# A change to a kernel

A Trainium2 kernel in Tile for eight cores. Each change is traced through the code before it is run; then its result is given, and at the end why.

## The inputs

From the reference program:

~~~python
D_MODEL = 2048
BATCH = 1
SEQ = 1024
DEPTH = 1
N_MIXERS = 2
EPS = 1e-6
CONV_WIDTH = 3
CONV_DIM = D_MODEL
GLA_HEADS = 4
GLA_KEY_DIM = D_MODEL // 2
GLA_VAL_DIM = D_MODEL
GLA_HEAD_K = GLA_KEY_DIM // GLA_HEADS
GLA_HEAD_V = GLA_VAL_DIM // GLA_HEADS
GLA_GATE_RANK = 16
GATE_LOGIT_NORMALIZER = 16.0
GLA_CHUNK = 64
GLA_IN_DIM = 2 * GLA_KEY_DIM + 2 * GLA_VAL_DIM + GLA_GATE_RANK
kernel_name = "hybrid_shortconv_gla_interleaved"
_drawn_inputs = setup_float32
def setup_float32(seed: int = 0) -> dict:
    key = jax.random.key(0)
    ks = jax.random.split(key, 16)
    nrm = lambda k, shape, s: jax.random.normal(k, shape, jnp.float32) * s
    return {
        "x": nrm(ks[0], (BATCH, SEQ, D_MODEL), 1.0),
        "norm0_w": 1.0 + nrm(ks[1], (D_MODEL,), 0.02),
        "conv0_w_in": nrm(ks[2], (D_MODEL, 4 * CONV_DIM), D_MODEL ** -0.5),
        "conv0_w_conv": nrm(ks[3], (CONV_DIM, CONV_WIDTH), CONV_WIDTH ** -0.5),
        "conv0_w_out": nrm(ks[4], (CONV_DIM, D_MODEL), CONV_DIM ** -0.5),
        "norm1_w": 1.0 + nrm(ks[5], (D_MODEL,), 0.02),
        "gla1_w_in": nrm(ks[6], (D_MODEL, GLA_IN_DIM), D_MODEL ** -0.5),
        "gla1_w_gk2": nrm(ks[7], (GLA_GATE_RANK, GLA_KEY_DIM), GLA_GATE_RANK ** -0.5),
        "gla1_b_gk2": nrm(ks[8], (GLA_KEY_DIM,), 0.01),
        "gla1_gn_w": 1.0 + nrm(ks[9], (GLA_HEAD_V,), 0.02),
        "gla1_w_out": nrm(ks[10], (GLA_VAL_DIM, D_MODEL), GLA_VAL_DIM ** -0.5),
        "norm_f_w": 1.0 + nrm(ks[11], (D_MODEL,), 0.02),
    }
def setup_float32(seed=0):
    import zlib
    import numpy as np
    out = dict(_drawn_inputs(seed))
    spreads = {}
    factors = {}
    for name, (base, spread) in spreads.items():
        noise = np.random.default_rng([zlib.crc32(name.encode()), seed]).standard_normal(out[name].shape)
        drawn = base * np.exp(spread * noise) if base else spread * noise
        out[name] = __import__('jax').numpy.asarray(drawn.astype(out[name].dtype))
    for name, factor in factors.items():
        out[name] = (out[name] * factor).astype(out[name].dtype)
    return out
def setup_inputs():
    return {k: jnp.asarray(v).astype(jnp.bfloat16) for k, v in setup_float32(0).items()}
~~~

## The kernel

This version passes the check below.

~~~python
import concourse.bass as bass
from concourse import mybir
from concourse.libnrt import (
    PhysicalAddress,
    get_dma_mask_from_physical,
    logical_to_physical_core_id,
)
F32 = mybir.dt.float32
BF16 = mybir.dt.bfloat16
ACT = mybir.ActivationFunctionType
ALU = mybir.AluOpType
AX = mybir.AxisListType
ENG = mybir.EngineType
R = 8
T = 1024
D = 2048
P = 128
KT = D // P
HT = 512
QT = 256
CW = D // R
NW = CW + 2
EPS = 1e-6
RG = [list(range(8))]
ORDER = (3, 1, 2, 0)
K_OUTER = 12
def input_shard_spec():
    eight = ("core_a", "core_b", "hbm")
    return {"conv0_w_out": (None, eight), "conv0_w_conv": (eight, None)}
def kernel(tc, ins, outs):
    nc = tc.nc
    with tc.manual_schedule(engines={ENG.PE, ENG.DVE, ENG.Activation, ENG.Pool, ENG.SP}):
        _body(tc, nc, ins, outs)
def _body(tc, nc, ins, outs):
    x = ins["x"][0]
    w_in = ins["conv0_w_in"]
    w_out = ins["conv0_w_out"]
    w_conv = ins["conv0_w_conv"]
    n0 = ins["norm0_w"]
    nf = ins["norm_f_w"]
    out = outs[0][0]
    pid_act = nc.scalar.partition_id()
    pid = nc.gpsimd.partition_id()
    with (
        tc.sbuf_pool(name="big", bufs=1) as big,
        tc.sbuf_pool(name="wk", bufs=2) as wk,
        tc.psum_pool(name="ps", bufs=8) as ps,
    ):
        n0_t = wk.tile([1, D], BF16, name="ob")
        n0_f = big.tile([P, KT], F32, name="n0_f")
        wc_t = big.tile([P, 2, 3], BF16, name="wc_t")
        wc_f = big.tile([P, 2, 3], F32, name="wc_f")
        nf_b = big.tile([P, CW], BF16, name="nf_b")
        xT = [big.tile([P, KT, HT], BF16, name=f"xT{h}") for h in range(2)]
        wt = big.tile([P, KT, 4, CW], BF16, name="wt")
        wo = big.tile([P, KT, CW], BF16, name="wo")
        x_own = big.tile([P, T // P, CW], BF16, name="x_own")
        ones = big.tile([P, P], F32, name="ones")
        warm = big.tile([P, HT], BF16, name="warm")
        one = big.tile([1, 1], BF16, name="one")
        eps_t = big.tile([P, 1], F32, name="eps_t")
        mhalf = big.tile([P, 1], F32, name="mhalf")
        PIECES = {"A": (0, HT, (0, 1)), "B1": (HT, QT, (0, 1)), "B2a": (HT + QT, QT, (0,)), "B2b": (HT + QT, QT, (1,))}
        y = {n: big.tile([P, len(c), t], BF16, name=f"y{n}") for n, (_, t, c) in PIECES.items()}
        ya = {n: big.tile([P, R, len(c), t], BF16, name=f"ya{n}") for n, (_, t, c) in PIECES.items()}
        NT = T // P
        snd = [big.tile([P, NW], BF16, name=f"snd{t}") for t in range(NT)]
        fin = [big.tile([P, R, NW], BF16, name=f"fin{t}") for t in range(NT)]
        cu = [big.tile([P, 2 + T], F32, name=f"cu{c}") for c in range(2)]
        r_b = big.tile([P, T], F32, name="r_b")
        r2_b = big.tile([P, T], F32, name="r2_b")
        def new():
            return ps.tile([P, HT], F32, name="mm")
        nc.vector.memset(warm[:], 0.0)
        nc.vector.memset(one[:], 1.0)
        nc.vector.memset(eps_t[:], EPS)
        nc.vector.memset(mhalf[:], -0.5)
        nc.vector.memset(ones[:], 1.0 / D)
        for c in range(2):
            nc.vector.memset(cu[c][:, 0:2], 0.0)
        w_g = w_in.rearrange("k (g c) -> k g c", g=4)
        def load_w(eng, p, j):
            eng.dma_start(
                out=wt[:, j, :, :], in_=w_g[j * P : (j + 1) * P, :, bass.ds(p * CW, CW)]
            )
        load_w(nc.scalar, pid_act, 0)
        nc.scalar.dma_start(out=n0_t[:], in_=n0[:].unsqueeze(0))
        load_w(nc.scalar, pid_act, 1)
        for k, n in [(0, 1), (1, 1)] + [(k, 2) for k in range(2, KT, 2)]:
            nc.sync.dma_start_transpose(
                out=xT[0][:, k : k + n, :], in_=x[0:HT, k * P : (k + n) * P]
            )
        for q in range(4):
            nc.sync.dma_start_transpose(
                out=xT[1][:, 4 * q : 4 * q + 4, :], in_=x[HT:T, q * 512 : (q + 1) * 512]
            )
        with nc.allow_non_contiguous_dma(reason="small"):
            nc.sync.dma_start(out=wc_t[:], in_=w_conv.rearrange("(c p) w -> p c w", p=P))
        for j in range(2, KT):
            load_w(nc.gpsimd, pid, j)
        nc.gpsimd.dma_start(out=wo[:], in_=w_out.rearrange("(k p) c -> p k c", p=P))
        nc.gpsimd.dma_start(
            out=x_own[:], in_=x[:, bass.ds(pid * CW, CW)].rearrange("(t p) c -> p t c", p=P)
        )
        nc.gpsimd.dma_start(
            out=nf_b[:], in_=nf[bass.ds(pid * CW, CW)].unsqueeze(0).to_broadcast([P, CW])
        )
        for f in fin:
            nc.gpsimd.memset(f[:].rearrange("p r c -> p (r c)").bitcast(F32), 0.0)
        pw = new()
        for _ in range(5):
            nc.tensor.matmul(pw[:], lhsT=warm[:, 0:P], rhs=warm[:], start=True, stop=True)
        pn = new()
        for k in range(KT):
            nc.tensor.matmul(
                pn[:, k : k + 1], lhsT=n0_t[:, k * P : (k + 1) * P], rhs=one[:], start=True, stop=True
            )
        nc.vector.tensor_copy(n0_f[:], pn[:, 0:KT])
        def scale_w(j):
            nc.vector.tensor_scalar(
                out=wt[:, j, :, :], in0=wt[:, j, :, :], scalar1=n0_f[:, j : j + 1],
                scalar2=None, op0=ALU.mult,
            )
        accs = {}
        def squares(h, ks, eng):
            for k in ks:
                if k == 0:
                    accs[h] = wk.tile([P, HT], F32, name="acc")
                    nc.scalar.activation(accs[h][:], xT[h][:, k, :], ACT.Square)
                else:
                    sq = wk.tile([P, HT], F32, name="sq")
                    nc.scalar.activation(sq[:], xT[h][:, k, :], ACT.Square)
                    eng.tensor_tensor(accs[h][:], accs[h][:], sq[:], op=ALU.add)
        def stats(h):
            st = new()
            nc.tensor.matmul(st[:], lhsT=ones[:], rhs=accs[h][:], start=True, stop=True)
            s = slice(h * HT, (h + 1) * HT)
            nc.vector.tensor_scalar(r2_b[:, s], st[:], EPS, None, op0=ALU.add)
            nc.vector.reciprocal(r2_b[:, s], r2_b[:, s])
            nc.scalar.activation(r_b[:, s], r2_b[:, s], ACT.Sqrt)
        def mm_in(pt, g, c, t0, tn, ks):
            h, o = t0 // HT, t0 % HT
            for k in ks:
                nc.tensor.matmul(
                    pt[:, 0:tn], lhsT=wt[:, k, g, c * P : (c + 1) * P], rhs=xT[h][:, k, o : o + tn],
                    start=(k == 0), stop=(k == KT - 1),
                )
        def mix(pt, c, t0, tn, dst):
            rs, r2s = r_b[:, t0 : t0 + tn], r2_b[:, t0 : t0 + tn]
            def tmp(n):
                return wk.tile([P, HT], F32, name=n)[:, 0:tn]
            zr, szr, cr, v0, v1 = (tmp(n) for n in ("zr", "szr", "cr", "v0", "v1"))
            o = 2 + t0
            nc.vector.tensor_tensor(zr, pt[3][:, 0:tn], rs, op=ALU.mult)
            nc.scalar.activation(zr, zr, ACT.Silu)
            nc.gpsimd.tensor_tensor(szr, zr, rs, op=ALU.mult)
            nc.vector.tensor_tensor(cr, pt[1][:, 0:tn], r2s, op=ALU.mult)
            nc.vector.tensor_tensor(cu[c][:, o : o + tn], pt[2][:, 0:tn], cr, op=ALU.mult)
            nc.scalar.activation(v0, cu[c][:, o - 2 : o - 2 + tn], ACT.Copy, scale=wc_f[:, c, 0:1])
            nc.vector.scalar_tensor_tensor(
                v1, cu[c][:, o - 1 : o - 1 + tn], wc_f[:, c, 1:2], v0, op0=ALU.mult, op1=ALU.add
            )
            nc.vector.scalar_tensor_tensor(
                v1, cu[c][:, o : o + tn], wc_f[:, c, 2:3], v1, op0=ALU.mult, op1=ALU.add
            )
            nc.vector.tensor_tensor(v1, v1, szr, op=ALU.mult)
            for d, lo, n in dst:
                nc.vector.tensor_tensor(d, pt[0][:, lo : lo + n], v1[:, lo : lo + n], op=ALU.mult)
        def group(c, t0, tn, dst):
            pt = {}
            for g in ORDER:
                pt[g] = new()
                mm_in(pt[g], g, c, t0, tn, range(KT))
            mix(pt, c, t0, tn, dst)
        def lhs_y(tt, k):
            r, c = k // 2, k % 2
            if tt < 4:
                return ya["A"][:, r, c, tt * P : (tt + 1) * P]
            if tt < 6:
                return ya["B1"][:, r, c, (tt - 4) * P : (tt - 3) * P]
            return ya["B2b" if c else "B2a"][:, r, 0, (tt - 6) * P : (tt - 5) * P]
        def mm_out(po, tt, ks, first, last):
            for i, k in enumerate(ks):
                nc.tensor.matmul(
                    po[:, 0:CW], lhsT=lhs_y(tt, k), rhs=wo[:, k, :],
                    start=(first and i == 0), stop=(last and i == len(ks) - 1),
                )
        def pre_norm(po, tt):
            s = snd[tt]
            rs = wk.tile([P, CW], F32, name="rs")
            nc.vector.tensor_tensor(rs[:], po[:, 0:CW], x_own[:, tt, :], op=ALU.add)
            junk = wk.tile([P, CW], F32, name="junk")
            ssq = wk.tile([P, 1], F32, name="ssq")
            nc.scalar.activation(junk[:], rs[:], ACT.Square, accum_out=ssq[:])
            nc.vector.tensor_tensor(s[:, 0:CW], rs[:], nf_b[:], op=ALU.mult)
            nc.vector.tensor_copy(s[:, CW : CW + 1], ssq[:])
            nc.vector.tensor_tensor(s[:, CW + 1 : NW], ssq[:], s[:, CW : CW + 1], op=ALU.subtract)
        def finish(tt, late):
            f = fin[tt]
            s1 = wk.tile([P, 1], F32, name="s1")
            nc.vector.tensor_reduce(s1[:], f[:, :, CW:NW], axis=AX.XY, op=ALU.add)
            s2 = wk.tile([P, 1], F32, name="s2")
            s3 = wk.tile([P, 1], F32, name="s3")
            if late:
                nc.scalar.activation(s2[:], s1[:], ACT.Sqrt, scale=1.0 / D, bias=eps_t[:])
                nc.vector.reciprocal(s3[:], s2[:])
            else:
                nc.vector.tensor_scalar(s2[:], s1[:], 1.0 / D, EPS, op0=ALU.mult, op1=ALU.add)
                nc.gpsimd.tensor_tensor(s3[:], s2[:], mhalf[:], op=ALU.pow)
            if tt >= 6:
                ob = wk.tile([P, R, CW], BF16, name="ob")
                o = ob[:]
            else:
                o = f[:, :, 0:CW]
            nc.vector.tensor_scalar(o, f[:, :, 0:CW], s3[:], None, op0=ALU.mult)
            nc.sync.dma_start(
                out=out[tt * P : (tt + 1) * P, :].rearrange("p (r c) -> p r c", r=R), in_=o
            )
        for k in range(KT):
            scale_w(k)
            squares(0, [k], nc.vector)
        nc.vector.tensor_copy(wc_f[:], wc_t[:])
        with tc.collective(
            replica_groups=RG,
            shared_outs=[t[:] for t in ya.values()] + [t[:] for t in fin],
            sems=len(PIECES) + NT,
        ) as cc:
            sem_y = dict(zip(PIECES, cc.sems))
            sem_f = cc.sems[len(PIECES) :]
            def gather_y(n):
                inc = cc.remote_dma_broadcast_einops(
                    ya[n][:], y[n][:], remote_sem=sem_y[n], repeat="R p c t -> S p R c t"
                )
                cc.wait_inc(sem_y[n], inc, acquire=[ya[n][:]])
            def gather_f(tts):
                for arm in tc.SwitchCoreId([ENG.Pool]):
                    me = arm.logical % R
                    phys = [
                        logical_to_physical_core_id(arm.logical - me + q, arm.node_id_4, trn_type="TRN2")
                        for q in range(R)
                    ]
                    masks = [get_dma_mask_from_physical(q, phys[0]) for q in phys]
                    pa = PhysicalAddress.from_phys(phys[0])
                    for tt in tts:
                        cc.remote_dma(
                            fin[tt][:, me, :], snd[tt][:], remote_sem=sem_f[tt],
                            pid=pa.pnc, routing_id=pa.rid, dma_engine_mask=masks[me],
                        )
                    if me == 0:
                        for tt in tts:
                            cc.wait_inc(
                                sem_f[tt], sum(m.bit_count() for m in masks), acquire=[fin[tt][:]]
                            )
            pt = {(g, c): new() for c in range(2) for g in ORDER if (g, c) != (0, 1)}
            for k in range(K_OUTER):
                for (g, c), t in pt.items():
                    mm_in(t, g, c, 0, HT, [k])
            stats(0)
            for (g, c), t in pt.items():
                mm_in(t, g, c, 0, HT, range(K_OUTER, KT))
            squares(1, range(0, 8), nc.gpsimd)
            mix({g: pt[g, 0] for g in range(4)}, 0, 0, HT, [(y["A"][:, 0, :], 0, HT)])
            squares(1, range(8, 16), nc.gpsimd)
            pt[0, 1] = new()
            mm_in(pt[0, 1], 0, 1, 0, HT, range(KT))
            mix({g: pt[g, 1] for g in range(4)}, 1, 0, HT, [(y["A"][:, 1, :], 0, HT)])
            gather_y("A")
            pt = {}
            for g in ORDER:
                pt[g] = new()
                mm_in(pt[g], g, 0, HT, HT, range(KT))
                if g == 1:
                    stats(1)
            mix(pt, 0, HT, HT, [(y["B1"][:, 0, :], 0, QT), (y["B2a"][:, 0, :], QT, QT)])
            gather_y("B2a")
            for tt in range(4):
                po = new()
                mm_out(po, tt, range(KT), True, True)
                pre_norm(po, tt)
            gather_f(range(4))
            group(1, HT, QT, [(y["B1"][:, 1, :], 0, QT)])
            gather_y("B1")
            for tt in range(4):
                finish(tt, False)
            group(1, HT + QT, QT, [(y["B2b"][:, 0, :], 0, QT)])
            gather_y("B2b")
            for tt in (4, 5):
                po = new()
                mm_out(po, tt, range(KT), True, True)
                pre_norm(po, tt)
                gather_f([tt])
            p6, p7 = new(), new()
            mm_out(p6, 6, range(0, KT, 2), True, False)
            mm_out(p7, 7, range(0, KT, 2), True, False)
            finish(4, True)
            mm_out(p6, 6, range(1, KT, 2), False, True)
            pre_norm(p6, 6)
            gather_f([6])
            finish(5, True)
            mm_out(p7, 7, range(1, KT, 2), False, True)
            pre_norm(p7, 7)
            gather_f([7])
            finish(6, True)
            finish(7, True)
~~~

## The check

Each version is built for the chip and then run in the instruction-level simulator with its race detector on. The run must end, and the outputs must be finite and agree with the reference within bounds. A version can fail by a data race, a semaphore race, a deadlock, NaN or inf, wrong values, a read of memory that it has not written, or a refusal by the build. The simulator fills memory that was never written with NaN and refuses most reads of bytes that still belong to an earlier tile. Tile gives a tile its slot at its first write; tiles of one tag take their slots in the order in which the code first writes them, while other ready work may be reordered; a deadlock over slots is found when the kernel is built. The race detector takes semaphore waits and drains, with what follows from them, as order. Queue order serves between TensorE's matmuls and transposes, except in the row-tile case below; on another engine it does not order a compute instruction's write after an earlier compute instruction's read, whatever the distance. It also counts as data races, when nothing orders them, two engines on one PSUM bank and 32-partition quadrant, reads included; two matmuls from different row tiles of one tiling mode into one bank and quadrant; and two Pool instructions in which different Q7 cores both read or both write the same 16 partitions, the cores being counted from each operand's start partition. A wait on an engine's compute instruction covers its earlier compute instructions. Most reads of SBUF or PSUM bytes last written under another tensor's name are refused, padding included.

## Change 1, to the kernel above

~~~diff
--- before.py
+++ after.py
@@ -1,5 +1,6 @@
 import concourse.bass as bass
 from concourse import mybir
+from concourse.masks import make_identity
 from concourse.libnrt import (
     PhysicalAddress,
     get_dma_mask_from_physical,
@@ -39,7 +40,6 @@
     n0 = ins["norm0_w"]
     nf = ins["norm_f_w"]
     out = outs[0][0]
-    pid_act = nc.scalar.partition_id()
     pid = nc.gpsimd.partition_id()
     with (
         tc.sbuf_pool(name="big", bufs=1) as big,
@@ -55,7 +55,8 @@
         wt = big.tile([P, KT, 4, CW], BF16, name="wt")
         wo = big.tile([P, KT, CW], BF16, name="wo")
         x_own = big.tile([P, T // P, CW], BF16, name="x_own")
-        ones = big.tile([P, P], F32, name="ones")
+        ones = big.tile([P, P], BF16, name="ones")
+        ident = big.tile([P, P], BF16, name="ident")
         warm = big.tile([P, HT], BF16, name="warm")
         one = big.tile([1, 1], BF16, name="one")
         eps_t = big.tile([P, 1], F32, name="eps_t")
@@ -83,8 +84,9 @@
             eng.dma_start(
                 out=wt[:, j, :, :], in_=w_g[j * P : (j + 1) * P, :, bass.ds(p * CW, CW)]
             )
+        nc.scalar.dma_start(out=n0_t[:], in_=n0[:].unsqueeze(0))
+        pid_act = nc.scalar.partition_id()
         load_w(nc.scalar, pid_act, 0)
-        nc.scalar.dma_start(out=n0_t[:], in_=n0[:].unsqueeze(0))
         load_w(nc.scalar, pid_act, 1)
         for k, n in [(0, 1), (1, 1)] + [(k, 2) for k in range(2, KT, 2)]:
             nc.sync.dma_start_transpose(
@@ -98,6 +100,9 @@
             nc.sync.dma_start(out=wc_t[:], in_=w_conv.rearrange("(c p) w -> p c w", p=P))
         for j in range(2, KT):
             load_w(nc.gpsimd, pid, j)
+        for f in fin:
+            nc.gpsimd.memset(f[:].rearrange("p r c -> p (r c)").bitcast(F32), 0.0)
+        make_identity(nc, ident[:])
         nc.gpsimd.dma_start(out=wo[:], in_=w_out.rearrange("(k p) c -> p k c", p=P))
         nc.gpsimd.dma_start(
             out=x_own[:], in_=x[:, bass.ds(pid * CW, CW)].rearrange("(t p) c -> p t c", p=P)
@@ -105,16 +110,17 @@
         nc.gpsimd.dma_start(
             out=nf_b[:], in_=nf[bass.ds(pid * CW, CW)].unsqueeze(0).to_broadcast([P, CW])
         )
-        for f in fin:
-            nc.gpsimd.memset(f[:].rearrange("p r c -> p (r c)").bitcast(F32), 0.0)
         pw = new()
-        for _ in range(5):
-            nc.tensor.matmul(pw[:], lhsT=warm[:, 0:P], rhs=warm[:], start=True, stop=True)
+        def warm_up(n):
+            for _ in range(n):
+                nc.tensor.matmul(pw[:], lhsT=warm[:, 0:P], rhs=warm[:], start=True, stop=True)
+        warm_up(6)
         pn = new()
         for k in range(KT):
             nc.tensor.matmul(
                 pn[:, k : k + 1], lhsT=n0_t[:, k * P : (k + 1) * P], rhs=one[:], start=True, stop=True
             )
+        warm_up(4)
         nc.vector.tensor_copy(n0_f[:], pn[:, 0:KT])
         def scale_w(j):
             nc.vector.tensor_scalar(
@@ -122,7 +128,7 @@
                 scalar2=None, op0=ALU.mult,
             )
         accs = {}
-        def squares(h, ks, eng):
+        def squares(h, ks):
             for k in ks:
                 if k == 0:
                     accs[h] = wk.tile([P, HT], F32, name="acc")
@@ -130,7 +136,10 @@
                 else:
                     sq = wk.tile([P, HT], F32, name="sq")
                     nc.scalar.activation(sq[:], xT[h][:, k, :], ACT.Square)
-                    eng.tensor_tensor(accs[h][:], accs[h][:], sq[:], op=ALU.add)
+                    acc = accs[h]
+                    if k == KT - 1:
+                        accs[h] = wk.tile([P, HT], BF16, name="accb")
+                    nc.vector.tensor_tensor(accs[h][:], acc[:], sq[:], op=ALU.add)
         def stats(h):
             st = new()
             nc.tensor.matmul(st[:], lhsT=ones[:], rhs=accs[h][:], start=True, stop=True)
@@ -145,33 +154,45 @@
                     pt[:, 0:tn], lhsT=wt[:, k, g, c * P : (c + 1) * P], rhs=xT[h][:, k, o : o + tn],
                     start=(k == 0), stop=(k == KT - 1),
                 )
-        def mix(pt, c, t0, tn, dst):
-            rs, r2s = r_b[:, t0 : t0 + tn], r2_b[:, t0 : t0 + tn]
-            def tmp(n):
-                return wk.tile([P, HT], F32, name=n)[:, 0:tn]
-            zr, szr, cr, v0, v1 = (tmp(n) for n in ("zr", "szr", "cr", "v0", "v1"))
-            o = 2 + t0
-            nc.vector.tensor_tensor(zr, pt[3][:, 0:tn], rs, op=ALU.mult)
-            nc.scalar.activation(zr, zr, ACT.Silu)
-            nc.gpsimd.tensor_tensor(szr, zr, rs, op=ALU.mult)
-            nc.vector.tensor_tensor(cr, pt[1][:, 0:tn], r2s, op=ALU.mult)
-            nc.vector.tensor_tensor(cu[c][:, o : o + tn], pt[2][:, 0:tn], cr, op=ALU.mult)
-            nc.scalar.activation(v0, cu[c][:, o - 2 : o - 2 + tn], ACT.Copy, scale=wc_f[:, c, 0:1])
-            nc.vector.scalar_tensor_tensor(
-                v1, cu[c][:, o - 1 : o - 1 + tn], wc_f[:, c, 1:2], v0, op0=ALU.mult, op1=ALU.add
-            )
-            nc.vector.scalar_tensor_tensor(
-                v1, cu[c][:, o : o + tn], wc_f[:, c, 2:3], v1, op0=ALU.mult, op1=ALU.add
-            )
-            nc.vector.tensor_tensor(v1, v1, szr, op=ALU.mult)
-            for d, lo, n in dst:
-                nc.vector.tensor_tensor(d, pt[0][:, lo : lo + n], v1[:, lo : lo + n], op=ALU.mult)
-        def group(c, t0, tn, dst):
-            pt = {}
-            for g in ORDER:
-                pt[g] = new()
-                mm_in(pt[g], g, c, t0, tn, range(KT))
-            mix(pt, c, t0, tn, dst)
+        class Mix:
+            def __init__(self, c, t0, tn, dst):
+                self.c, self.t0, self.tn, self.dst = c, t0, tn, dst
+                self.rs, self.r2s = r_b[:, t0 : t0 + tn], r2_b[:, t0 : t0 + tn]
+            def tmp(self, n):
+                return wk.tile([P, HT], F32, name=n)[:, 0 : self.tn]
+            def z(self, p):
+                zr, self.szr = self.tmp("zr"), self.tmp("szr")
+                nc.vector.tensor_tensor(zr, p[:, 0 : self.tn], self.rs, op=ALU.mult)
+                nc.scalar.activation(zr, zr, ACT.Silu)
+                nc.gpsimd.tensor_tensor(self.szr, zr, self.rs, op=ALU.mult)
+            def cc(self, p):
+                self.cr = self.tmp("cr")
+                nc.vector.tensor_tensor(self.cr, p[:, 0 : self.tn], self.r2s, op=ALU.mult)
+            def u(self, p):
+                v0, self.v1 = self.tmp("v0"), self.tmp("v1")
+                c, tn, o = self.c, self.tn, 2 + self.t0
+                v1 = self.v1
+                nc.vector.tensor_tensor(cu[c][:, o : o + tn], p[:, 0:tn], self.cr, op=ALU.mult)
+                nc.scalar.activation(v0, cu[c][:, o - 2 : o - 2 + tn], ACT.Copy, scale=wc_f[:, c, 0:1])
+                nc.vector.scalar_tensor_tensor(
+                    v1, cu[c][:, o - 1 : o - 1 + tn], wc_f[:, c, 1:2], v0, op0=ALU.mult, op1=ALU.add
+                )
+                nc.vector.scalar_tensor_tensor(
+                    v1, cu[c][:, o : o + tn], wc_f[:, c, 2:3], v1, op0=ALU.mult, op1=ALU.add
+                )
+                nc.vector.tensor_tensor(v1, v1, self.szr, op=ALU.mult)
+            def b(self, p):
+                for d, lo, n in self.dst:
+                    nc.vector.tensor_tensor(
+                        d, p[:, lo : lo + n], self.v1[:, lo : lo + n], op=ALU.mult
+                    )
+            def step(self, g, p):
+                (self.b, self.cc, self.u, self.z)[g](p)
+            def gates(self, gs):
+                for g in gs:
+                    p = new()
+                    mm_in(p, g, self.c, self.t0, self.tn, range(KT))
+                    self.step(g, p)
         def lhs_y(tt, k):
             r, c = k // 2, k % 2
             if tt < 4:
@@ -185,40 +206,36 @@
                     po[:, 0:CW], lhsT=lhs_y(tt, k), rhs=wo[:, k, :],
                     start=(first and i == 0), stop=(last and i == len(ks) - 1),
                 )
-        def pre_norm(po, tt):
+        def pre_norm(po, tt, added):
             s = snd[tt]
-            rs = wk.tile([P, CW], F32, name="rs")
-            nc.vector.tensor_tensor(rs[:], po[:, 0:CW], x_own[:, tt, :], op=ALU.add)
-            junk = wk.tile([P, CW], F32, name="junk")
-            ssq = wk.tile([P, 1], F32, name="ssq")
-            nc.scalar.activation(junk[:], rs[:], ACT.Square, accum_out=ssq[:])
-            nc.vector.tensor_tensor(s[:, 0:CW], rs[:], nf_b[:], op=ALU.mult)
-            nc.vector.tensor_copy(s[:, CW : CW + 1], ssq[:])
-            nc.vector.tensor_tensor(s[:, CW + 1 : NW], ssq[:], s[:, CW : CW + 1], op=ALU.subtract)
+            if added:
+                rs = po[:, 0:CW]
+            else:
+                rs = wk.tile([P, CW], F32, name="rs")[:]
+                nc.vector.tensor_tensor(rs, po[:, 0:CW], x_own[:, tt, :], op=ALU.add)
+            junk = wk.tile([P, CW], BF16, name="junk")
+            nc.scalar.activation(junk[:], rs, ACT.Square, accum_out=s[:, CW : CW + 1])
+            nc.vector.tensor_tensor(s[:, 0:CW], rs, nf_b[:], op=ALU.mult)
         def finish(tt, late):
             f = fin[tt]
-            s1 = wk.tile([P, 1], F32, name="s1")
-            nc.vector.tensor_reduce(s1[:], f[:, :, CW:NW], axis=AX.XY, op=ALU.add)
-            s2 = wk.tile([P, 1], F32, name="s2")
-            s3 = wk.tile([P, 1], F32, name="s3")
+            s1, s2, s3 = (wk.tile([P, 1], F32, name=n) for n in ("s1", "s2", "s3"))
+            nc.vector.tensor_reduce(s1[:], f[:, :, CW : CW + 1], axis=AX.XY, op=ALU.add)
             if late:
                 nc.scalar.activation(s2[:], s1[:], ACT.Sqrt, scale=1.0 / D, bias=eps_t[:])
                 nc.vector.reciprocal(s3[:], s2[:])
             else:
                 nc.vector.tensor_scalar(s2[:], s1[:], 1.0 / D, EPS, op0=ALU.mult, op1=ALU.add)
                 nc.gpsimd.tensor_tensor(s3[:], s2[:], mhalf[:], op=ALU.pow)
-            if tt >= 6:
-                ob = wk.tile([P, R, CW], BF16, name="ob")
-                o = ob[:]
-            else:
-                o = f[:, :, 0:CW]
-            nc.vector.tensor_scalar(o, f[:, :, 0:CW], s3[:], None, op0=ALU.mult)
-            nc.sync.dma_start(
-                out=out[tt * P : (tt + 1) * P, :].rearrange("p (r c) -> p r c", r=R), in_=o
-            )
+            ob = wk.tile([P, R, CW], BF16, name="ob")
+            o_v = out[tt * P : (tt + 1) * P, :].rearrange("p (r c) -> p r c", r=R)
+            n = 2 if tt >= 6 else 1
+            for i in range(n):
+                h = slice(i * R // n, (i + 1) * R // n)
+                nc.vector.tensor_scalar(ob[:, h, :], f[:, h, 0:CW], s3[:], None, op0=ALU.mult)
+                (nc.scalar if i else nc.sync).dma_start(out=o_v[:, h, :], in_=ob[:, h, :])
         for k in range(KT):
             scale_w(k)
-            squares(0, [k], nc.vector)
+            squares(0, [k])
         nc.vector.tensor_copy(wc_f[:], wc_t[:])
         with tc.collective(
             replica_groups=RG,
@@ -243,7 +260,7 @@
                     pa = PhysicalAddress.from_phys(phys[0])
                     for tt in tts:
                         cc.remote_dma(
-                            fin[tt][:, me, :], snd[tt][:], remote_sem=sem_f[tt],
+                            fin[tt][:, me, 0 : CW + 1], snd[tt][:, 0 : CW + 1], remote_sem=sem_f[tt],
                             pid=pa.pnc, routing_id=pa.rid, dma_engine_mask=masks[me],
                         )
                     if me == 0:
@@ -251,54 +268,72 @@
                             cc.wait_inc(
                                 sem_f[tt], sum(m.bit_count() for m in masks), acquire=[fin[tt][:]]
                             )
+            def out_tile(tt):
+                po = new()
+                mm_out(po, tt, range(KT), True, True)
+                pre_norm(po, tt, False)
             pt = {(g, c): new() for c in range(2) for g in ORDER if (g, c) != (0, 1)}
             for k in range(K_OUTER):
                 for (g, c), t in pt.items():
                     mm_in(t, g, c, 0, HT, [k])
+            squares(1, range(0, 4))
             stats(0)
             for (g, c), t in pt.items():
                 mm_in(t, g, c, 0, HT, range(K_OUTER, KT))
-            squares(1, range(0, 8), nc.gpsimd)
-            mix({g: pt[g, 0] for g in range(4)}, 0, 0, HT, [(y["A"][:, 0, :], 0, HT)])
-            squares(1, range(8, 16), nc.gpsimd)
-            pt[0, 1] = new()
-            mm_in(pt[0, 1], 0, 1, 0, HT, range(KT))
-            mix({g: pt[g, 1] for g in range(4)}, 1, 0, HT, [(y["A"][:, 1, :], 0, HT)])
+            squares(1, range(4, 8))
+            m = Mix(0, 0, HT, [(y["A"][:, 0, :], 0, HT)])
+            for g in ORDER:
+                m.step(g, pt[g, 0])
+            squares(1, range(8, 12))
+            m = Mix(1, 0, HT, [(y["A"][:, 1, :], 0, HT)])
+            for g in ORDER[:3]:
+                m.step(g, pt[g, 1])
+            m.gates([0])
             gather_y("A")
-            pt = {}
-            for g in ORDER:
-                pt[g] = new()
-                mm_in(pt[g], g, 0, HT, HT, range(KT))
-                if g == 1:
-                    stats(1)
-            mix(pt, 0, HT, HT, [(y["B1"][:, 0, :], 0, QT), (y["B2a"][:, 0, :], QT, QT)])
+            squares(1, range(12, 16))
+            m = Mix(0, HT, HT, [(y["B1"][:, 0, :], 0, QT), (y["B2a"][:, 0, :], QT, QT)])
+            p3 = new()
+            mm_in(p3, 3, 0, HT, HT, range(KT))
+            stats(1)
+            m.step(3, p3)
+            m.gates(ORDER[1:])
             gather_y("B2a")
-            for tt in range(4):
-                po = new()
-                mm_out(po, tt, range(KT), True, True)
-                pre_norm(po, tt)
-            gather_f(range(4))
-            group(1, HT, QT, [(y["B1"][:, 1, :], 0, QT)])
+            out_tile(0)
+            gather_f([0])
+            out_tile(1)
+            gather_f([1])
+            out_tile(2)
+            finish(0, False)
+            gather_f([2])
+            out_tile(3)
+            finish(1, False)
+            gather_f([3])
+            finish(2, False)
+            m = Mix(1, HT, QT, [(y["B1"][:, 1, :], 0, QT)])
+            m.gates(ORDER[:2])
+            finish(3, False)
+            m.gates(ORDER[2:])
             gather_y("B1")
-            for tt in range(4):
-                finish(tt, False)
-            group(1, HT + QT, QT, [(y["B2b"][:, 0, :], 0, QT)])
+            m = Mix(1, HT + QT, QT, [(y["B2b"][:, 0, :], 0, QT)])
+            m.gates(ORDER[:2])
+            out_tile(4)
+            gather_f([4])
+            out_tile(5)
+            gather_f([5])
+            m.gates(ORDER[2:3])
+            finish(4, True)
+            m.gates(ORDER[3:])
             gather_y("B2b")
-            for tt in (4, 5):
-                po = new()
-                mm_out(po, tt, range(KT), True, True)
-                pre_norm(po, tt)
-                gather_f([tt])
-            p6, p7 = new(), new()
-            mm_out(p6, 6, range(0, KT, 2), True, False)
-            mm_out(p7, 7, range(0, KT, 2), True, False)
-            finish(4, True)
-            mm_out(p6, 6, range(1, KT, 2), False, True)
-            pre_norm(p6, 6)
-            gather_f([6])
             finish(5, True)
-            mm_out(p7, 7, range(1, KT, 2), False, True)
-            pre_norm(p7, 7)
-            gather_f([7])
+            last = {tt: new() for tt in (6, 7)}
+            for tt, po in last.items():
+                nc.tensor.matmul(
+                    po[:, 0:CW], lhsT=ident[:], rhs=x_own[:, tt, :], start=True, stop=False
+                )
+                mm_out(po, tt, range(0, KT, 2), False, False)
+            for tt, po in last.items():
+                mm_out(po, tt, range(1, KT, 2), False, True)
+                pre_norm(po, tt, True)
+            gather_f([6, 7])
             finish(6, True)
             finish(7, True)
~~~

### Trace

1. The diff, in order.
 - Import `make_identity`. `pid_act` moves after the `n0_t` load on the Activation queue.
 - `ones` becomes BF16 [P,P]; new `ident` BF16 [P,P].
 - `fin` memsets move before the `wo` load; `make_identity` follows them.
 - `warm_up(6)`, the `pn` matmuls, `warm_up(4)` into `pw`.
 - `squares` always adds on DVE; the last add writes new tag `accb`, BF16.
 - `mix`/`group` become class `Mix` with steps b, cc, u, z.
 - `pre_norm` gains `added`, `junk` is BF16, `accum_out` goes to `s[:, CW:CW+1]` in BF16, and the residual column is dropped.
 - `finish` reduces one column, always uses tag `ob`, and splits the store for tt 6 and 7.
 - `gather_f` sends 257 of 258 columns.
 - The main sequence is reordered, and tiles 6 and 7 add x by an identity matmul.

2. Space, in bytes per partition, rounded to 32.
 - `big` before: n0_f 64, wc_t 32, wc_f 32, nf_b 512, xT 32768, wt 32768, wo 8192, x_own 4096, ones 512, warm 1024, three small tiles 96, y 4096, ya 32768, snd 8×544 = 4352, fin 8×4128 = 33024, cu 8256, r_b and r2_b 8192. The sum is 170784. After the change ones 256 plus ident 256 keeps it equal.
 - `wk` before, per buffer: ob 4096, acc 2048, sq 2048, five temporaries 10240, rs 1024, junk 1024, ssq 32, s1 to s3 96: 20608, twice is 41216. Total 212000.
 - After: accb +1024, junk −512, ssq −32: 21088, twice is 42176. Total 212960.
 - The Trainium skill gives about 208 KiB usable after the DMA scratch, 212992 bytes. It fits by 32 bytes on this count. Any further reserve by the builder is not printed, so this stays a residual risk.

3. Is the norm statistic still legal and correct? `nc.vector.memset(ones[:], 1.0 / D)` is 2^-11, exact in BF16. `stats` multiplies BF16 `ones` by BF16 `accb`, so the operand kinds match. For k=0 ACT writes `acc`; k=1..14 add in place in F32; k=15 reads `acc` and writes `accb`. The calls for h=1 are 0–3, 4–7, 8–11, 12–15, and `accs[1]` persists between them. `stats(1)` follows the last call. Rounding 128 partition sums once to BF16 is a relative error near 2^-9 each, mostly averaged out. No fault.

4. PSUM slots. The first writes are pw, pn, seven pt tiles, then st. pw and pn take two slots and pt six; the seventh pt and st take the slots of pw and pn, which come free after pw's last matmul, which precedes both on PE, and after `tensor_copy(n0_f...)`. That copy waits on neither pt nor st, and `warm_up(4)` writes another bank than the copy reads. No cycle.

5. `Mix` indices. `(self.b, self.cc, self.u, self.z)[g]` with ORDER 3,1,2,0 runs z, cc, u, b. So `szr` and `cr` are set before `u`, and `v1` before `b`. For group c=1 of the first half, three steps use existing tiles, then `gates([0])` allocates the eighth accumulator and consumes it. In the second half `stats(1)` comes after p3's matmuls but before `m.step(3, p3)`, so `r_b[:, 512:1024]` is written before `zr` reads it. `cu[1]` for t0=768 reads columns 768..1025; 768 and 769 come from the t0=512 piece, written earlier. Closed.

6. Could the new interleaving hang across cores? Pool's order is gather 0, gather 1, pow 0, gather 2, pow 1, gather 3, pow 2, the szr of the B1 piece, pow 3. Gather 2 needs snd[2], whose DVE write precedes `finish(0)` on DVE. Pow 0 needs fin[0], which every core sends before it. Each later send depends only on earlier receipts, and all cores share the order, so progress follows by induction. For the tail, `out_tile(4)` reads ya["B1"], gathered before the B2b piece began; B2b is sent after g=0, before tiles 6 and 7 read it. No cycle over slots appears: each p is consumed on DVE in PE's order, except that the `st` of `stats` is read before the pt tiles and before p3, and it takes a slot whose earlier tile does not wait on it.

7. Remote payload. `fin[tt][:, me, 0 : CW + 1]` receives 514 bytes at offset 516·me; me=7 ends at 3612+514 = 4126 of 4128. The source columns 0..255 are written by DVE and 256 by ACT. Column 257 of snd is unwritten, but neither sent nor read: `finish` reduces `f[:, :, CW : CW + 1]`. The memset of fin still precedes the collective. Semaphore increments per tile are unchanged, one semaphore each.

8. `accum_out=s[:, CW : CW + 1]`: is a BF16 accumulator output allowed? The Trainium skill says that the accumulator adds the fp32 results along the free dimension and works with bf16 or fp32. So the sum rounds once at the write, to SBUF, at byte 512, aligned to 2. Eight such sums are added in F32, costing at most about 2^-9 in the mean square and half that in the scale. Values are safe. Whether the builder's low-precision check covers this operand is not printed.

9. Do two readers collide on PSUM for tiles 6 and 7? `rs = po[:, 0:CW]` is read by ACT's Square and by DVE's multiply, with no data dependence between them. The Trainium skill states that ScalarE and VectorE reads of one bank and quadrant collide. Tile's bank tracker serializes any same-bank pair of two engines within a tensor, and both reads name the same tile, so a wait is inserted. The DVE multiply has one PSUM input and nf_b from SBUF, legal.

10. Identity matmul. `ident` is written by Pool, `x_own` by DMA, both under their own names before PE reads. It runs start=True, then eight even k without start, then eight odd k with the last stop. Tiles 6 and 7 have separate banks, so neither start clears the other. The product is x in token rows, matching the earlier `x_own` add. Closed.

11. Stores. `ob` tags: n0_t, then eight tiles over two slots. Slot reuse waits on the DMA read. For tt≥6 halves 0:4 and 4:8 go to SP and Activation with disjoint bytes. In `finish`, `n` as generator variable does not leak into `n = 2`.

12. Weighing. Nothing followed through ends in a race, hang or bad value. The riskiest new access is the pair of PSUM reads in `pre_norm(po, tt, True)`, closed by bank-level tracking on the single tile `po`. The remaining doubt is a build refusal, over the 32-byte margin or the BF16 accumulator. The forecast is a pass.

Verdict before the run: it passes the check (chance of passing: 66 in 100).

### Result

The version was refused by the build.

~~~text
ValueError: Not accumulating in float32! This might be a precision bug. Fix or silence `with nc.allow_low_precision(reason=...):`
~~~

## Trying a fix

Step 8 found it as an open doubt: `accum_out=s[:, CW : CW + 1]` sums 256 squares into a BF16 column, likely the non-float32 accumulation that the message names. An F32 `[P, 1]` tile can take the sum; a new tag's 64 bytes would break step 2's 32-byte margin, so it borrows `s1`.

~~~diff
--- before.py
+++ after.py
@@ -215,6 +215,8 @@
                 nc.vector.tensor_tensor(rs, po[:, 0:CW], x_own[:, tt, :], op=ALU.add)
             junk = wk.tile([P, CW], BF16, name="junk")
-            nc.scalar.activation(junk[:], rs, ACT.Square, accum_out=s[:, CW : CW + 1])
+            ssq = wk.tile([P, 1], F32, name="s1")
+            nc.scalar.activation(junk[:], rs, ACT.Square, accum_out=ssq[:])
             nc.vector.tensor_tensor(s[:, 0:CW], rs, nf_b[:], op=ALU.mult)
+            nc.vector.tensor_copy(s[:, CW : CW + 1], ssq[:])
         def finish(tt, late):
             f = fin[tt]
~~~

The only `accum_out` is now F32, and DVE rounds it once into the sent column, as the kernel did before. Tag `s1` keeps the count at 212960 bytes. Its two slots rotate over sums and finishes in code order; each waits only for an earlier reader, so no cycle appears. Left are the 32-byte margin, faults hidden behind the refusal, and the BF16 `accb` add, should the check cover it; the earlier BF16 subtract passed. Chance of passing: 74 in 100.

The patched version was refused by the build.

~~~text
ValueError: Not enough space for pool "wk" with 41.1875 kb per partition, max_allocated=0 in MemoryType.SB. There was 41.0625 kb per partition left
Pool allocated at kernel.py:46
~~~

### A second try, on top of the first

The F32 sum removed the first fault; the build now shows a space fault behind it, which change 1 already had. The message's 41.1875 kb for `wk` is 42176 bytes, step 2's figure: two buffers of 21088. The 41.0625 kb left is 42048, so 128 bytes are missing. With `big` at 170784 only 212832 can be used, 160 below step 2's 212992. The new `accb` tag, 1024 bytes per buffer, raised `wk` from 41216; that `junk` and `ssq` became smaller or vanished did not offset it. The repair must free 128 bytes and keep every live value. `junk` is never read and is first written after both `accb` tiles have had their only reads, in `stats(0)` and `stats(1)`, so it can borrow that tag: `wk` drops to 41152.

~~~diff
--- before.py
+++ after.py
@@ -214,5 +214,5 @@
                 rs = wk.tile([P, CW], F32, name="rs")[:]
                 nc.vector.tensor_tensor(rs, po[:, 0:CW], x_own[:, tt, :], op=ALU.add)
-            junk = wk.tile([P, CW], BF16, name="junk")
+            junk = wk.tile([P, CW], BF16, name="accb")
             ssq = wk.tile([P, 1], F32, name="s1")
             nc.scalar.activation(junk[:], rs, ACT.Square, accum_out=ssq[:])
~~~

`wk` needs 41152 bytes and 42048 are left, a margin of 896. The first two junk writes wait for matmuls of `stats(0)` and `stats(1)`, which precede every output tile on PE; later ones wait only for earlier Activation writes, so no cycle arises. Nothing reads junk, so stale names do not matter. Left are faults that neither refusal let the simulator reach, such as the interleaved sends or the paired PSUM reads. Chance of passing: 79 in 100.

The patched version passed the check.

The run confirms both hunks together for this check, not on a chip; try 1 shows that the F32 sum clears the refusal. The pair cures both faults for the check. It gives up the direct BF16 sum for a DVE copy, and the separate `junk` slots. The first try's "would break step 2's 32-byte margin" is false: `wk` was already 128 bytes too large. Tag `sq` could have held `junk` as well; no run tested that.

## Why change 1 failed

The first rule comes from the message: the builder refuses an accumulator output of `nc.scalar.activation` that is not float32, unless the context that it names surrounds it. The first refusal prints no instruction, but that refusal was gone once the sum went to an F32 tile. Before the change, `ssq` received the accumulation in F32, and `tensor_copy` rounded it into the BF16 column afterwards.

The second rule is one of space: without `offset=`, the slots of a pool's tags, `bufs` for each tag, must fit in what the pools opened before it leave. Before the change `wk` was small enough to fit beside a `big` of equal size.

On a chip. The build refuses this version, so no program exists and nothing reaches a chip.

The trace in hindsight. Step 8 reached the deciding operand and set it aside: "Whether the builder's low-precision check covers this operand is not printed." It judged the values safe, and step 12 forecast a pass. The check names a refusal by the build among the failures, and the diff puts a BF16 accumulator output in place of an F32 one with nothing to permit it, so this doubt deserved more weight. Step 8 also read much into the Trainium skill's page "ScalarE activation tables: per-element evaluation and per-set limits". That page says that bf16 or fp32 operands and the accumulator output work the same whichever table is read, not that the builder accepts a BF16 accumulator output. Taking the numerical argument as decisive was the error: the builder goes by the dtype.

Step 2's "It fits by 32 bytes on this count" did not hold in the build. Its size for `wk` was exact, but less space was left than it assumed. Its residual risk, "Any further reserve by the builder", was the right place to doubt, and a margin that thin deserved more weight too. The runs do not say what takes the missing space.

Step 6 stands: `cc.wait_inc` by default holds no engine, and later accesses to the `acquire=` buffers wait. One thing that makes a later send depend on an earlier receipt is the Pool `pow`, which waits for the DVE reduction of `fin[tt]`, as the step says.

To carry over. When a change sends the `accum_out` of an `nc.scalar.activation` into a tile that is not F32, outside `nc.allow_low_precision(reason=...)`, expect the builder to refuse it; sound arithmetic does not satisfy the builder's dtype check. When a space count fits by only a few bytes, treat the fit as open, since one refusal can hide the next.
